# A change to a kernel

A Trainium2 kernel in raw Bass. Each change is traced through the code before it is run; then its result is given, and at the end why.

## The inputs

From the reference program:

~~~python
D_MODEL = 1024
BATCH = 1
SEQ = 256
DEPTH = 1
M_HEADS = 4
M_HEAD_DIM = 128
M_WIDTH = M_HEADS * M_HEAD_DIM
M_CHUNK = 128
CONV_WIDTH = 4
N_HEADS = 8
N_KV_GROUPS = 2
N_REP = N_HEADS // N_KV_GROUPS
N_HEAD_DIM = 64
N_WIDTH = N_HEADS * N_HEAD_DIM
N_KV_WIDTH = N_KV_GROUPS * N_HEAD_DIM
CMP_BLOCK = 32
CMP_STRIDE = 16
CMP_HIDDEN = 2 * N_HEAD_DIM
SEL_BLOCK = 64
SEL_TOPK = 16
WINDOW = 512
NSA_Q_BLOCK = 64
REL_BUCKETS = 32
REL_MAX_DIST = 1024
N_BRANCH = 2
BRANCH_WIDTH = 512
D_FF = -(-8 * D_MODEL // (3 * 256)) * 256
RMS_EPS = 1e-6
BIG = 1e9
IN_SIZES = (M_WIDTH, M_WIDTH, M_WIDTH, M_WIDTH, M_HEADS, M_HEADS,
            N_WIDTH, 6 * N_KV_WIDTH, 3 * N_HEADS, N_BRANCH * D_MODEL)
D_IN_TOTAL = sum(IN_SIZES)
MEM_LEN = 256
EPS = 1e-6
GLA_HEADS = 4
GLA_DK = D_MODEL // 8
GLA_DV = D_MODEL // 4
GLA_GATE_RANK = 16
GLA_GATE_TEMP = 16.0
GLA_CHUNK = 64
DSA_HEADS = 8
DSA_KV_HEADS = 2
DSA_HEAD_DIM = 128
IDX_HEADS = 8
IDX_DIM = 64
IDX_TOPK_MAX = 256
Q_BLOCK = 128
def setup_inputs(seed=0):
    out = dict(first_inputs(seed))
    for name, value in second_inputs(seed + 1).items():
        if name != "x":
            out[name + "_2"] = value
    return out
def setup_inputs(seed=0):
    import zlib
    import numpy as np
    out = dict(_drawn_inputs(seed))
    spreads = {}
    factors = {'g_mlstm_head': 5.229,
     'g_mem_2': 8.0,
     'b_gla_a2_2': 3.368,
     'gla_norm_2': 45.553,
     'dsa_q_norm_2': 38.992,
     'dsa_k_norm_2': 35.07,
     'idx_k_norm_2': 19.335,
     'mem_q_norm_2': 8.0,
     'mem_k_norm_2': 8.0,
     'b_r1_2': 64.0,
     'b_r2_2': 48.096,
     'g_ffn_2': 8.0}
    for name, (base, spread) in spreads.items():
        noise = np.random.default_rng([zlib.crc32(name.encode()), seed]).standard_normal(out[name].shape)
        drawn = base * np.exp(spread * noise) if base else spread * noise
        out[name] = jnp.asarray(drawn.astype(out[name].dtype))
    for name, factor in factors.items():
        out[name] = (out[name] * factor).astype(out[name].dtype)
    return out
~~~

## The kernel

This version passes the check below. Parts that the changes do not touch are left out, as marked.

~~~python
from contextlib import ExitStack
import math
import numpy as np
import concourse.bass as bass
from concourse import mybir
F32 = mybir.dt.float32
F32R = mybir.dt.float32r
ALU = mybir.AluOpType
ACT = mybir.ActivationFunctionType
AX = mybir.AxisListType
P = 128
T = 256
TT = T // P
D = 1024
KT = D // P
# ... lines 16 to 19 left out
HI = 3
# ... lines 21 to 37 left out
GH, GK, GV, GRANK, GCHUNK = 4, 128, 256, 16, 64
# ... lines 39 to 45 left out
NGRP, PERG = 4, 4
# ... lines 47 to 75 left out
    after = (i[None, :] > i[:, None]).astype(f)
# ... lines 77 to 92 left out
class Count:
    def __init__(self, sem, plan):
        self.sem, self.plan, self.n = sem, plan, 0
    def did(self, *step):
        self.n += 1
        self.plan[step] = self.n
        return self.sem, 1
    def done(self, *step):
        return self.sem, self.plan.get(step, 1)
def program(nc, dram, out, plan):
# ... lines 103 to 121 left out
    ones_r = sb("ones_r", [P, P], F32R)
# ... lines 123 to 139 left out
    bank = [ctx.enter_context(nc.psum_tensor(f"bank{b}", [P, 512], F32)) for b in range(8)]
    def place(offset, name, shape, dtype=F32):
        with ExitStack() as into:
            if offset:
                sb("before_" + name, [P, offset // 4], into=into)
            return sb(name, shape, dtype, into=into)
# ... lines 146 to 161 left out
    KB = 1024
# ... lines 163 to 248 left out
    R_ = NGRP + NEXP
# ... lines 250 to 253 left out
    EIGHT = [8 * KB + 8448 + 4352 + 8 * KB * i + APART[i] for i in range(11)]
    mem = place(EIGHT[0], "mem", [P, TT, D])
    mkT = place(EIGHT[0], "mkT", [P, 8, T])
    cum = place(EIGHT[0], "cum", [P, GH, T])
    ex = place(EIGHT[0] + 4 * KB, "ex", [P, GH, T])
    EXTRA = EIGHT[10] + 8 * KB
    score = place(EXTRA, "score", [P, TT, T])
    pick = place(EXTRA + 2 * KB, "pick", [P, TT, T])
# ... lines 262 to 300 left out
    o_d_hi = place(EIGHT[10], "o_d_hi", [P, KT, T], F32R)
    ik_sq = place(EXTRA + 4 * KB, "ik_sq", [P, TT, IDIM])
    slot_no = place(9 * KB, "slot_no", [P, P])
    NT = NGRP + 1
    NU = NT * PERG
    ring_more = [place(EIGHT[i], f"ring{i}", [P, KT, SW]) for i in (0, 2, 8, 9)]
    w_lo_more = [place(EIGHT[i], f"w_lo{i}", [P, KT, SW], F32R) for i in (0, 2, 8, 9)]
    w_hi_more = [place(EIGHT[i] - 192, f"w_hi{i}", [P, KT, SW], F32R) for i in (7, 10)]
    x_hi = place(EIGHT[10], "x_hi", [P, TT, D], F32R)
    x_lo = place(EIGHT[7], "x_lo", [P, TT, D], F32R)
    xgs = [place(EIGHT[3 + 2 * i] - 192, "xgs_" + n, [P, KT, NGRP * P], F32R) for i, n in enumerate(("hi", "lo"))]
    xgo = [place(EIGHT[1] + 4 * KB * i, "xgo_" + n, [P, KT, P], F32R) for i, n in enumerate(("hi", "lo"))]
    y_rows = place(EXTRA, "y_rows", [P, D])
    y_back = place(EIGHT[3], "y_back", [P, TT, D])
    silued = [place(KB * i, f"silued{i}", [P, SW]) for i in range(2)]
    hidden = [place(2 * KB + KB * i, f"hidden{i}", [P, SW]) for i in range(2)]
    turned_h = [[place(4 * KB + 2 * KB * i + KB * j, f"turned_{n}{i}", [P, 2, P], F32R)
                 for j, n in enumerate(("hi", "lo"))] for i in range(2)]
    onehot = xT_hi[:, 0:5, :].rearrange("p a b -> p (a b)").rearrange("p (t g s) -> p t g s", t=TT, g=NT)
    onehotT = xT_lo[:, 0, :]
    GATHER_BANK = (4, 6, 7, 0, 1, 2, 5, 4)
    SCATTER_BANK = ((0, 1), (6, 7))
    def slots_of(g):
        return xgo if g == NGRP else [v[:, :, g * P:(g + 1) * P] for v in xgs]
    state = [state01[:, 0, :, :], state01[:, 1, :, :], state2[:, :, :]]
    sb("below_second", [P, (8 * KB + 8448) // 4], into=second_ctx)
    def two(name, shape, dtype=F32):
        return sb(name, shape, dtype, into=second_ctx)
    b_r = two("b_r", [P, NGRP + NEXP])
    iota4 = two("iota4", [P, 4])
    from4 = two("from4", [P, 4])
    scaled = two("scaled", [P, 3])
    s_head = {n: two("s_" + n, [P, c]) for n, c in (("mk", 8), ("ik", 2), ("mq", 8), ("gla", 8), ("dk", 4), ("dq", 16))}
    rl = two("rl", [P, TT, NGRP + NEXP])
    r_tmp = two("r_tmp", [P, TT, NEXP])
    r_key = two("r_key", [P, TT, 4])
    r_one = two("r_one", [P, 2, TT, 4])
    one_g = two("one_g", [P, TT, 4], F32R)
    r_el = two("r_el", [P, TT, 4])
# ... lines 340 to 345 stand in the diff
    over_g = two("over_g", [P, 1])
    over_i = two("over_i", [P, 1], mybir.dt.int32)
    row_i = two("row_i", [P, TT], mybir.dt.uint32)
    decay = two("decay", [P, GH, T // GCHUNK])
    narrow = two("narrow", [P, TT, NSMALL2])
    ik2 = two("ik2", [P, TT, 2, IDIM])
    ikT = two("ikT", [P, T])
    best = two("best", [P, TT, 8])
    smx = two("smx", [P, 2, 4])
    ssm = two("ssm", [P, 2, 4])
    second_ctx.close()
    ikw = narrow[:, :, GRANK:]
    loads = {n: sem("load_" + n) for n in ("x", "mix", "first", "ident", "const", "rows", "rows2", "broadcast", "rel", "small", "cmp", "broadcast2", "rev", "copies", "strip", "twice", "mem", "second",
# ... lines 359 to 377 left out
    moe_pe, moe_vec, moe_act, moe_pool = (count("moe_" + e) for e in ("pe", "vec", "act", "pool"))
# ... lines 379 to 407 left out
    MOE = SLAB["moe"]
    MOE_ORDER = []
    for u in range(NU):
        MOE_ORDER += [("first", u), ("second", u)] + ([("down", u - 2)] if u >= 2 else [])
    MOE_ORDER += [("down", NU - 2), ("down", NU - 1)]
    MOE_SLAB = {step: MOE + i for i, step in enumerate(MOE_ORDER)}
    for (step, u), slab in MOE_SLAB.items():
        if step != "down":
            LOADS[slab] = 2
    MORE_HI = 5
    SLOT = [s % RAW for s in range(MOE)] + [RAW + i % 8 if i % 8 < RAW else (MOE + i) % RAW for i in range(3 * NU)]
    FREED_BY = [s - RAW if s >= RAW else None for s in range(MOE)] + \
        [SLAB["o_dsa0"] if i < RAW else MOE + i - 2 * RAW for i in range(3 * NU)]
    HI_SLOT = [s % HI for s in range(MOE + HI)]
    for i in range(HI, 3 * NU):
        HI_SLOT.append(i if i < MORE_HI else HI_SLOT[MOE + i - MORE_HI])
    RAWS = [ring[:, r, :, :] for r in range(RAW)] + [v[:, :, :] for v in ring_more]
    LOWS = [w_lo[:, r, :, :] for r in range(RAW)] + [v[:, :, :] for v in w_lo_more]
    HIGHS = [w_hi[:, r, :, :] for r in range(HI)] + [v[:, :, :] for v in w_hi_more]
# ... lines 427 to 476 left out
            return bank[j]
        return bank[(4, 6)[z] + j % 2]
    split = {"hi": 0, "lo": 0}
    def halves(s):
        return (slice(0, KT // 2), slice(KT // 2, KT)) if s < MOE else (slice(0, KT),)
    def parts_of(s, n):
        return 2 * s + n + 1 if s < MOE else MOE + s + 1
    def high(act, end):
        for s in range(split["hi"], end):
            act.wait_ge(*loaded(s))
# ... lines 487 to 493 stand in the diff
                act.activation(HIGHS[HI_SLOT[s]][:, k, :], RAWS[SLOT[s]][:, k, :], ACT.Copy).then_inc(w_hi_ready, 1)
        split["hi"] = max(split["hi"], end)
    def low(vec, end):
        for s in range(split["lo"], end):
            for n, k in enumerate(halves(s)):
                vec.wait_ge(w_hi_ready, parts_of(s, n))
                vec.tensor_tensor(LOWS[SLOT[s]][:, k, :], RAWS[SLOT[s]][:, k, :], HIGHS[HI_SLOT[s]][:, k, :].bitcast(F32),
                                  ALU.subtract).then_inc(w_lo_ready, 1)
        split["lo"] = max(split["lo"], end)
    def split_hi(act, name, j=0):
        high(act, min(SLAB[name] + j + 1 + HI, SLABS))
    def split_lo(vec, name, j=0):
        low(vec, min(SLAB[name] + j + 1 + HI, SLABS))
# ... lines 507 to 520 left out
    def slab_rows(pe, s, operand, ready=None, out=None, start=0, end=KT, inside={}, columns=range(2)):
        for n in columns:
            for k in range(start, end):
                if n == 0 and k in inside:
                    inside[k]()
# ... lines 526 to 533 left out
    def slab_tokens(pe, s, operand, ready=None, steps=None, out=half):
        for t, k in steps or [(t, k) for t in range(TT) for k in range(KT)]:
# ... lines 536 to 539 left out
            ins = product(pe, out(s, t),
                          [([v[:, k, t * P:(t + 1) * P] for v in operand], [w[:, k, :] for w in w_parts(s)])],
                          k == 0 and (t == 0 or steps is None), k == KT - 1, skip_group_check=steps is not None)
        return ins
    def slab_wide(pe, s, operand, ready=None):
        for t in range(TT):
            if t and not SECOND[s] and s in BANKED and BANKED[s] + 1 >= 2:
                pe.wait_ge(bank_read[tokens_bank(s, t)], 2 * ((BANKED[s] + 1) // 2))
            for i in range(KT // 2):
# ... lines 549 to 553 left out
                ins = product(pe, bank[tokens_bank(s, t)][:, :],
                              [([v[:, k, t * P:(t + 1) * P] for v in operand],
                                [w.rearrange("p (k a) c -> p k (a c)", a=2)[:, i, :] for w in w_parts(s)])],
                              k == 0, k == KT - 1, skip_group_check=True)
# ... lines 558 to 574 left out
    def narrow_parts_lo(vec, name, src, parts):
        vec.wait_ge(*norm_act.done("narrow", name))
        vec.tensor_tensor(parts[:, :, 1, :], src[:, :, :], parts[:, :, 0, :].bitcast(F32), ALU.subtract)\
           .then_inc(*norm_vec.did("narrow", name))
    def narrow_product(pe, name, dst, parts, operand, n):
        pe.wait_ge(*norm_vec.done("narrow", name))
        for t in range(TT):
            for k in range(KT):
                x_hi, x_lo = (v[:, k, t * P:(t + 1) * P] for v in operand)
                pe.matmul(dst[:, t * 2 * n:(t + 1) * 2 * n], x_hi, parts[:, k, :, :], start=(k == 0), stop=False,
                          skip_group_check=True)
                ins = pe.matmul(dst[:, t * 2 * n:t * 2 * n + n], x_lo, parts[:, k, 0, :], start=False,
                                stop=(k == KT - 1), skip_group_check=True)
# ... lines 588 to 591 left out
    def norm_square(act, name, src, *ready, to=None):
        for w in ready:
            act.wait_ge(*w)
        for t in range(TT):
            act.activation(xn[:, t, :] if to is None else to[:, t, :], src[:, t, :], ACT.Square, accum_out=ss[:, t:t + 1])\
# ... lines 597 to 609 left out
    def norm_scale(vec, name, src, dst=None, meanwhile=None):
# ... lines 611 to 613 left out
        if meanwhile is not None:
            meanwhile()
        vec.wait_ge(*norm_pool.done("root", name))
        for t in range(TT):
            vec.tensor_scalar((xn if dst is None else dst)[:, t, :], src[:, t, :], ss[:, 2 + t:3 + t], None, ALU.mult)\
# ... lines 619 to 635 left out
    def turned_lo(vec, name, n, hi, lo, gain):
        for k in range(n):
            vec.wait_ge(*norm_act.done("gain", name, k | 1))
            vec.scalar_tensor_tensor(lo[:, k, :], bank[4 + k // 2][:, (k % 2) * T:(k % 2 + 1) * T], gain(k),
                                     hi[:, k, :].bitcast(F32), ALU.mult, ALU.subtract)\
# ... lines 641 to 789 left out
    def units_pe(pe, name, ready, before_last=None):
# ... lines 791 to 797 left out
        def down(e):
# ... lines 799 to 805 left out
            for b in range(4):
                t, c = b // 2, (b % 2) * 512
                ins = product(pe, bank[b][:, :],
                              [([h[:, m, t * P:(t + 1) * P] for h in (h_hi, h_lo)],
                                [w[:, m, c:c + 512] for w in (wh, wl)]) for m in range(2)], e == 0, e == n - 1,
                              skip_group_check=True)
# ... lines 812 to 839 left out
    def units_vec(vec, name, between=None, last=None):
# ... lines 841 to 970 left out
    def _(pool):
# ... lines 972 to 1026 left out
        pool.dma_start(dram["moe_rows"][NGRP * P:NGRP * P + 1, :], y_rows[0:1, :]).then_inc(loads["y_rows"], 16)
# ... lines 1028 to 1031 left out
        pool.wait_ge(slab_used, MOE_SLAB["second", NEXP - 1] + 1)
        pool.wait_ge(loads["y_rows"], 16 * (NGRP + 1))
# ... lines 1034 to 1038 left out
    def _(act):
# ... lines 1040 to 1436 left out
        load(small3[:, :, 0:NGRP], dram["w_r1_2"][0].rearrange("(k p) n -> p k n", p=P), "router")
        load(small3[:, :, NGRP:R_], dram["w_r2_2"][0].rearrange("(k p) n -> p k n", p=P), "router")
# ... lines 1439 to 1449 left out
        def raw_high(lo, hi):
            act.activation(x_hi[:, :, lo:hi], x[:, :, lo:hi], ACT.Copy).then_inc(*moe_act.did("x_hi", hi))
# ... lines 1452 to 1458 left out
        def raw_turned(j):
            act.wait_ge(*moe_pe.done("turn", j))
# ... lines 1461 to 1471 left out
        evicted(act, SLAB["out2"] + 2)
        raw_high(2 * SW, 3 * SW)
        squares(1, 2 * SW, 3 * SW)
        raw_turned(2)
        squares(2, 3 * SW, D)
        raw_high(3 * SW, D)
        split_hi(act, "out2", 3)
        act.wait_ge(*b2_vec.done("rl"))
        act.activation(r_tmp[:, :, 0:NGRP], r_tmp[:, :, 0:NGRP], ACT.Exp).then_inc(*b2_act.did("g_exp"))
        for k in range(KT):
# ... lines 1482 to 1487 stand in the diff
        def after(step, u):
            high(act, min(MOE_SLAB[step, u] + 1 + MORE_HI, SLABS))
        def hidden_high(u):
            act.wait_ge(*moe_pe.done("turned", u))
            act.activation(turned_h[u % 2][0][:, :, :], bank[2][:, 0:T].rearrange("p (m s) -> p m s", m=2), ACT.Copy)\
               .then_inc(*moe_act.did("h_hi", u))
        def result_rows(g):
            act.wait_ge(slab_used, MOE_SLAB["down", g * PERG + PERG - 1] + 1)
            act.wait_ge(loads["y_rows"], 16 * (g + 1))
            for c in range(2):
                act.activation(y_rows[:, c * 512:(c + 1) * 512], bank[4 + 2 * (g % 2) + c][:, :], ACT.Copy)\
                   .then_inc(*moe_act.did("y_rows", g, c))
        def result_high(g):
            for c in range(2):
                act.wait_ge(*(moe_pe.done("half_down") if c == 0 else (slab_used, MOE_SLAB["down", NU - 1] + 1)))
# ... lines 1503 to 1505 left out
        for u in range(NU):
            g = u // PERG
# ... lines 1508 to 1510 left out
            act.wait_ge(slab_used, MOE_SLAB["second", u] + 1)
            if u == 0:
                act.wait_ge(*moe_vec.done("weigh_s"))
            if u >= 2:
                act.wait_ge(*moe_vec.done("h", u - 2))
            act.activation(silued[u % 2][:, :], bank[u % 2][:, 0:SW], ACT.Silu, scale=weigh_s[:, g, 0:1])\
               .then_inc(*moe_act.did("silu", u))
            after("second", u)
            if u >= 2:
                after("down", u - 2)
                if (u - 2) % PERG == PERG - 1:
                    result_rows((u - 2) // PERG)
            if u == 1:
                for k in range(KT):
                    act.wait_ge(*moe_pe.done("gather_over"))
                    act.activation(xgo[0][:, k, :], bank[6 + k // 4][:, (k % 4) * P:(k % 4 + 1) * P], ACT.Copy,
                                   scale=col("g_ffn2", k)).then_inc(*moe_act.did("over", k))
            if u == 4:
                act.wait_ge(*moe_pe.done("onehotT"))
                act.activation(onehotT[:, :], bank[3][:, 0:T], ACT.Copy).then_inc(*moe_act.did("onehotT"))
        hidden_high(NU - 1)
        result_high(NGRP)
    @block.vector
    def _(vec):
        tt_, ts_, stt_ = vec.tensor_tensor, vec.tensor_scalar, vec.scalar_tensor_tensor
# ... lines 1536 to 1539 left out
        def first_low(k, n):
            vec.wait_ge(w_hi_ready, parts_of(0, n))
            tt_(LOWS[0][:, k, :], RAWS[0][:, k, :], HIGHS[0][:, k, :].bitcast(F32), ALU.subtract).then_inc(w_lo_ready, 1)
# ... lines 1543 to 1555 left out
        for k in range(KT):
# ... lines 1557 to 1559 left out
            stt_(xT_lo[:, k, :], mix_turned(k), cols_mix[:, k:k + 1], xT_hi[:, k, :].bitcast(F32), ALU.mult, ALU.subtract)\
# ... lines 1561 to 1570 left out
        low(vec, HI)
# ... lines 1572 to 1599 left out
        stt_(lf[:, :, :], fz[:, :, :], 0.0, fe[:, :, :], ALU.min, ALU.subtract).then_inc(*ml_vec.did("lf"))
# ... lines 1601 to 1608 left out
        tt_(cc[:, :, :], gate_in[:, :, 0:4], bc[:, 0, :, :], ALU.subtract).then_inc(*ml_vec.did("cc"))
# ... lines 1610 to 1634 left out
        tt_(w_st[:, 0, :], w_st[:, 0, :], m1[:, :], ALU.subtract).then_inc(*ml_vec.did("a0m"))
        tt_(w_st[:, 1, :], m1[:, :], mm[:, 1, :], ALU.subtract).then_inc(*ml_vec.did("s_inter"))
# ... lines 1637 to 1789 left out
        for k in range(4):
            vec.wait_ge(*ml_act.done("yT", k | 1))
            stt_(ysT_lo[:, k, :], bank[2 + k // 2][:, (k % 2) * T:(k % 2) * T + T], col("g_head", k),
                 ysT_hi[:, k, :].bitcast(F32), ALU.mult, ALU.subtract).then_inc(*ml_vec.did("yT", k))
        def nsa_low(tt):
            vec.wait_ge(*ns_act.done("yT", tt))
            tt_(ysT_lo[:, 4:8, tt * P:tt * P + P], bank[2 + tt][:, :].rearrange("p (h q) -> p h q", h=4),
                ysT_hi[:, 4:8, tt * P:tt * P + P].bitcast(F32), ALU.subtract).then_inc(*ns_vec.did("yT", tt))
        def weigh(u):
            tt, g, br = u // 4, u // 2 % 2, u % 2
            K = (tt + 1) * P
            l = lg_nsa(u)[:, :, 0:K]
            vec.wait_ge(*ns_act.done("exp", u))
            vec.reciprocal(sm[:, u % 2, :], sm[:, u % 2, :]).then_inc(*ns_vec.did("rs", u))
            vec.wait_ge(*ns_vec.done("rs", u))
            tt_(sm[:, u % 2, :].rearrange("p (o i) -> p o i", o=2), sm[:, u % 2, :].rearrange("p (o i) -> p o i", o=2),
                gates[:, tt, g * NREP:(g + 1) * NREP, 1 + br].rearrange("p (i o) -> p o i", o=2), ALU.mult)\
                .then_inc(*ns_vec.did("gs", u))
            vec.wait_ge(*ns_vec.done("gs", u))
            tt_(l, l, along(sm[:, u % 2, :], K), ALU.mult).then_inc(*ns_vec.did("p", u))
# ... lines 1810 to 1927 left out
        vec.wait_ge(loads["second"], 16 * 7)
# ... lines 1929 to 1935 left out
        def weigh(t):
            K = (t + 1) * P
            vec.wait_ge(*b2_vec.done("iw"))
            vec.wait_ge(*b2_act.done("relu", t))
            for h in range(IH):
                w = ikw[:, t, IDIM + h:IDIM + h + 1]
                if h == 0:
                    ts_(score[:, t, 0:K], relu[:, h, 0:K], w, None, ALU.mult).then_inc(*b2_vec.did("idx", t, h))
                    continue
                vec.wait_ge(*b2_vec.done("idx", t, h - 1))
                stt_(score[:, t, 0:K], relu[:, h, 0:K], w, score[:, t, 0:K], ALU.mult, ALU.add)\
                    .then_inc(*b2_vec.did("idx", t, h))
# ... lines 1948 to 1972 left out
        stt_(fl, fl, 0.0, fz_, ALU.min, ALU.subtract).then_inc(*b2_vec.did("la"))
# ... lines 1974 to 2007 left out
        def branch_out(i):
# ... lines 2009 to 2023 left out
            if branch == 2:
                vec.wait_ge(*b2_act.done("merged", j))
                tt_(merged_lo[:, 2 * j:2 * j + 2, :], mergedT[:, 2 * j:2 * j + 2, :],
                    merged_hi[:, 2 * j:2 * j + 2, :].bitcast(F32), ALU.subtract).then_inc(*b2_vec.did("merged_lo", j))
# ... lines 2028 to 2040 left out
        for n in range(3):
# ... lines 2042 to 2044 left out
            for h in range(GH):
                src = bank[2 + 2 * n + h // 2][:, (h % 2) * GV:(h % 2 + 1) * GV]
                step = b2_vec.did("state", n) if h == GH - 1 else b2_vec.did("state_", n, h)
                if n == 0:
                    vec.tensor_copy(state[n][:, h, :], src).then_inc(*step)
                else:
                    stt_(state[n][:, h, :], state[n - 1][:, h, :], decay[:, h, n:n + 1], src, ALU.mult, ALU.add)\
                        .then_inc(*step)
# ... lines 2053 to 2074 left out
        def dsa_low(tt, g):
            vec.wait_ge(*b2_act.done("o", "dsa", tt, g))
            tt_(o_d_lo[:, g * DREP:(g + 1) * DREP, tt * P:(tt + 1) * P],
                bank[2][:, :].rearrange("p (h q) -> p h q", h=4),
                o_d_hi[:, g * DREP:(g + 1) * DREP, tt * P:(tt + 1) * P].bitcast(F32), ALU.subtract)\
# ... lines 2080 to 2093 left out
        vec.tensor_copy(ones_r[:, :], ones[:, :]).then_inc(*moe_vec.did("ones_r"))
        def raw_low(lo, hi):
            vec.wait_ge(*moe_act.done("x_hi", hi))
            tt_(x_lo[:, :, lo:hi], x[:, :, lo:hi], x_hi[:, :, lo:hi].bitcast(F32), ALU.subtract)\
                .then_inc(*moe_vec.did("x_lo", hi))
# ... lines 2099 to 2114 left out
        def last_turned(t):
            vec.wait_ge(*moe_pe.done("turn", 3, t))
# ... lines 2117 to 2120 left out
        vec.wait_ge(*moe_pe.done("half_out"))
# ... lines 2122 to 2125 left out
        def then(ins):
            steps[0] += 1
            ins.then_inc(*b2_vec.did("route", steps[0]))
            vec.wait_ge(*b2_vec.done("route", steps[0]))
        vec.wait_ge(*moe_act.done("square", 1, TT - 1))
        then(tt_(ss[:, 0:2], ss[:, 0:2], ss[:, 4:6], ALU.add))
        then(ts_(ss[:, 0:2], ss[:, 0:2], 1.0 / D, EPS, ALU.mult, ALU.add))
# ... lines 2133 to 2140 left out
        vec.wait_ge(*moe_pe.done("router"))
# ... lines 2142 to 2146 left out
        then(ins)
        def first_best(value, best_, one):
            then(vec.tensor_reduce(best_, value, AX.X, ALU.max))
# ... lines 2150 to 2153 left out
            then(ins)
            then(vec.tensor_reduce(r_s[:, 7, :], r_key[:, :, :], AX.X, ALU.max))
            return tt_(one, r_key[:, :, :], along(r_s[:, 7, :], 4), ALU.is_equal)
        group = rl[:, :, 0:NGRP]
        first_best(group, r_s[:, 0, :], one_g[:, :, :]).then_inc(*b2_vec.did("one_g"))
        tt_(r_tmp[:, :, 0:NGRP], group, along(r_s[:, 0, :], NGRP), ALU.subtract).then_inc(*b2_vec.did("rl"))
        vec.wait_ge(*moe_pe.done("rank"))
        then(tt_(slot_key[:, :, 0:NGRP], bank[3][:, 0:TT * NGRP].rearrange("p (t g) -> p t g", t=TT),
                 one_g[:, :, :].bitcast(F32), ALU.mult))
        for t in range(TT):
            tt_(onehot[:, t, 0:NGRP, :], spread(slot_no[:, :], (0, NGRP), (1, P)), along(slot_key[:, t, 0:NGRP], P),
                ALU.is_equal).then_inc(*moe_vec.did("onehot", t))
        then(vec.tensor_reduce(slot_key[:, :, NGRP], slot_key[:, :, 0:NGRP], AX.X, ALU.add))
        then(ts_(slot_key[:, :, NGRP], slot_key[:, :, NGRP], -float(P), None, ALU.add))
        for t in range(TT):
            tt_(onehot[:, t, NGRP, :], slot_no[:, :], along(slot_key[:, t, NGRP:NT], P)[:, 0, :],
                ALU.is_equal).then_inc(*moe_vec.did("onehot_over", t))
        split_lo(vec, "out2", 3)
        def gather_low(k):
            vec.wait_ge(*moe_act.done("gather", k))
            stt_(xgs[1][:, k, :], bank[GATHER_BANK[k]][:, :], col("g_ffn2", k), xgs[0][:, k, :].bitcast(F32),
                 ALU.mult, ALU.subtract).then_inc(*moe_vec.did("gather", k))
        def of_group(t):
            then(tt_(r_tmp[:, t, :].rearrange("p (g e) -> p g e", g=NGRP),
                     rl[:, t, NGRP:].rearrange("p (g e) -> p g e", g=NGRP),
                     along(one_g[:, t, :].bitcast(F32), PERG), ALU.mult))
        vec.tensor_copy(weigh_r[:, :, 0], ss[:, 2:4]).then_inc(*moe_vec.did("root_r"))
        gather_low(0)
        vec.wait_ge(*b2_act.done("g_exp"))
        then(vec.tensor_reduce(r_s[:, 1, :], r_tmp[:, :, 0:NGRP], AX.X, ALU.add))
        gather_low(1)
        then(vec.reciprocal(r_s[:, 1, :], r_s[:, 1, :]))
# ... lines 2186 to 2190 left out
        then(vec.tensor_reduce(r_el[:, :, :], r_tmp[:, :, :].rearrange("p t (g e) -> p t e g", g=NGRP), AX.X, ALU.add))
        gather_low(5)
        then(first_best(r_el[:, :, :], r_s[:, 2, :], r_one[:, 0, :, :]))
        gather_low(6)
        then(stt_(r_el[:, :, :], r_one[:, 0, :, :], NEG, r_el[:, :, :], ALU.mult, ALU.add))
        gather_low(7)
        then(first_best(r_el[:, :, :], r_s[:, 3, :], r_one[:, 1, :, :]))
        tt_(r_s[:, 4, :], r_s[:, 3, :], r_s[:, 2, :], ALU.subtract).then_inc(*b2_vec.did("l2"))
        vec.wait_ge(*b2_act.done("e_exp"))
        then(ts_(r_s[:, 6, :], r_s[:, 5, :], 1.0, None, ALU.add))
        then(vec.reciprocal(r_s[:, 6, :], r_s[:, 6, :]))
        then(tt_(r_s[:, 6, :], r_s[:, 6, :], r_s[:, 1, :], ALU.mult))
# ... lines 2203 to 2213 stand in the diff
        then(vec.tensor_reduce(over_g[:, :], over[:, :], AX.X, ALU.add))
        vec.tensor_copy(over_i[:, :], over_g[:, :]).then_inc(*moe_vec.did("over_i"))
        def after(step, u):
            low(vec, min(MOE_SLAB[step, u] + 1 + MORE_HI, SLABS))
        def hidden_low(u):
            vec.wait_ge(*moe_act.done("h_hi", u))
            tt_(turned_h[u % 2][1][:, :, :], bank[2][:, 0:T].rearrange("p (m s) -> p m s", m=2),
                turned_h[u % 2][0][:, :, :].bitcast(F32), ALU.subtract).then_inc(*moe_vec.did("h_lo", u))
        def result_low(g):
            for c in range(2):
                vec.wait_ge(*moe_act.done("y_hi", g, c))
                hi, lo = (v[:, 4 * c:4 * c + 4, :] for v in slots_of(g))
                tt_(lo, bank[4 + 2 * (g % 2) + c][:, :].rearrange("p (k d) -> p k d", k=4), hi.bitcast(F32), ALU.subtract)\
                    .then_inc(*moe_vec.did("y_lo", g, c))
        def gate_up(u):
            vec.wait_ge(*moe_act.done("silu", u))
            stt_(hidden[u % 2][:, :], bank[u % 2][:, SW:2 * SW], weigh_u[:, u // PERG, u % PERG:u % PERG + 1],
                 silued[u % 2][:, :], ALU.mult, ALU.mult).then_inc(*moe_vec.did("h", u))
        low(vec, MOE + MORE_HI)
        gate_up(0)
        after("first", 0)
        after("second", 0)
        for u in range(1, NU):
# ... lines 2237 to 2239 left out
            after("second", u)
            if u >= 2:
                after("down", u - 2)
            if u == 2:
                for k in range(KT):
                    vec.wait_ge(*moe_act.done("over", k | 3))
                    stt_(xgo[1][:, k, :], bank[6 + k // 4][:, (k % 4) * P:(k % 4 + 1) * P], col("g_ffn2", k),
                         xgo[0][:, k, :].bitcast(F32), ALU.mult, ALU.subtract).then_inc(*moe_vec.did("over", k))
            if u == 4:
                then(tt_(r_key[:, :, :], one_g[:, :, :].bitcast(F32), spread(iota4[:, :], (0, TT), (1, 4)), ALU.mult))
                then(vec.tensor_reduce(r_s[:, 7, :], r_key[:, :, :], AX.X, ALU.add))
                then(stt_(r_s[:, 7, :], r_s[:, 7, :], float(P), slot_key[:, :, NGRP], ALU.mult, ALU.add))
                then(ts_(r_s[:, 7, :], r_s[:, 7, :], P - 1.0, None, ALU.add))
                then(ts_(r_s[:, 6, :], r_s[:, 7, :], -1.0, float(NGRP * P), ALU.mult, ALU.add))
                then(stt_(r_s[:, 6, :], slot_key[:, :, NGRP], 0.5, r_s[:, 6, :], ALU.is_gt, ALU.mult))
                then(tt_(r_s[:, 7, :], r_s[:, 7, :], r_s[:, 6, :], ALU.add))
# ... lines 2256 to 2260 left out
        result_low(NGRP)
        for c in range(2):
            for t in range(TT):
                vec.wait_ge(*moe_pe.done("scatter", t, c))
# ... lines 2265 to 2268 left out
    def _(pe):
        mm_ = pe.matmul
# ... lines 2271 to 2285 left out
        for k in range(KT):
# ... lines 2287 to 2289 left out
            for n in range(2):
                ins = product(pe, half(0, n), [([w[:, k, n * P:(n + 1) * P] for w in w_parts(0)], [v[:, k, :] for v in x_parts])],
                              k + n == 0, k == KT - 1, skip_group_check=True)
# ... lines 2293 to 2296 left out
        for k in range(KT):
            both = small1_parts[:, k:k + 2, :, :].rearrange("p k a n -> p (k a n)")
            for v in x_parts:
                ins = mm_(bank[4][:, 0:T], both, v[:, k, :], start=(k == 0 and v is xT_hi),
                          stop=(k == KT - 1 and v is xT_lo))
        ins.then_inc(*in1_pe.did("small_rows"))
        pe.wait_ge(loads["rel"], 16 * 3)
        mm_(bank[3][0:NH, 0:REV], rel[:, :], oh_rev[:, :], start=True, stop=True).then_inc(*setup_pe.did("rev"))
# ... lines 2305 to 2316 left out
        mm_(bank[4][:, 0:8], tri[:, :], lf[:, :, :].rearrange("p t h -> p (t h)"), start=True, stop=True)
        mm_(bank[4][:, 8:16], ones[:, :], lf[:, :, :].rearrange("p t h -> p (t h)"), start=True, stop=True)\
# ... lines 2319 to 2321 left out
        for c in range(TT):
            for h in range(MH):
                ins = mm_(bank[5 + c][:, h * P:(h + 1) * P], spread(cc[:, c, h:h + 1], (0, P)), ident[:, :],
# ... lines 2325 to 2328 left out
        for c in range(TT):
            pe.wait_ge(*ml_vec.done("masked", c))
            for h in range(MH):
                ins = mm_(bank[5 + c][:, h * P:(h + 1) * P], spread(mm[:, c, h:h + 1], (0, P)), ident[:, :],
# ... lines 2333 to 2341 left out
        for c, b in enumerate((4, 7)):
            for h in range(MH):
                ins = mm_(bank[b][:, h * P:(h + 1) * P], qk[:, 4 + h, c * P:(c + 1) * P], qk[:, h, c * P:(c + 1) * P],
# ... lines 2345 to 2349 left out
        for n in range(CMP_PAIRS):
            for j in range(2):
                ins = mm_(bank[3][compressed(j), 0:P], blk[:, j, n, :, :].rearrange("p g c -> p (g c)"),
# ... lines 2353 to 2365 left out
        mm_(bank[3][:, 0:NG * NCMP], w_cmp2k[:, :, :].rearrange("p a d -> p (a d)"), hid[:, 0, :],
# ... lines 2367 to 2485 left out
        def cover(u):
            s = SLAB["merge"] + FILL[u]
            slab_in(pe, s)
            slab_rows(pe, s, x_parts, inside={4 if u == 2 else 7: lambda: logits(u + 1)}).then_inc(slab_used, 1)
# ... lines 2490 to 2555 left out
        pe.wait_ge(loads["second"], 16 * 7)
# ... lines 2557 to 2608 left out
        for t in range(TT):
            for h in range(GH):
                ins = mm_(bank[6 + t][:, h * P:(h + 1) * P], ki[:, h, t * P:(t + 1) * P],
# ... lines 2612 to 2625 left out
        for n in range(3):
            lo = (n % 2) * GCHUNK
            for h in range(GH):
                ins = mm_(bank[2 + 2 * n + h // 2][:, (h % 2) * GV:(h % 2 + 1) * GV],
# ... lines 2630 to 2636 left out
        for t in range(TT):
            for h in range(GH):
                mm_(o_gla(t, h), att[:, t, h, :], gv[:, t, h * GV:(h + 1) * GV], start=(h % 2 == 0), stop=False,
                    skip_group_check=True)
        for chunks in ((1, 2), (3,)):
            for h in range(GH):
                for n in chunks:
                    t, c = n // 2, n % 2
                    ins = mm_(o_gla(t, h)[c * GCHUNK:(c + 1) * GCHUNK, :], gqk[:, h, n * GCHUNK:(n + 1) * GCHUNK],
                              state[n - 1][:, h, :], start=False, stop=(n != 2), skip_group_check=True)
# ... lines 2647 to 2679 left out
        for steps in (early, [(0, 6), (0, 7)] + [(1, k) for k in range(KT)]):
            for s in (SLAB["out2"], SLAB["out2"] + 1):
                if steps is early:
# ... lines 2683 to 2685 left out
                if steps is not early:
# ... lines 2687 to 2694 left out
        def raw_turn(j):
            evicted(pe, SLAB["out2"] + j)
            turn_raw(j, range(TT)).then_inc(*moe_pe.did("turn", j))
        def router(k, tokens=range(TT)):
            for t in tokens:
                pe.wait_ge(*(moe_act.done("xT", k) if k < KT - 2 else moe_vec.done("xT", k, t)))
                ins = mm_(bank[2 + t][:, 0:R_], xT_raw[:, k, t * P:(t + 1) * P], small3[:, k, :], start=(k == 0),
# ... lines 2702 to 2707 left out
        slab_tokens(pe, last, (merged_hi, merged_lo), None, [(0, k) for k in range(KT)], apart)\
            .then_inc(*moe_pe.did("half_out"))
# ... lines 2710 to 2714 left out
        turn_raw(3, (0,)).then_inc(*moe_pe.did("turn", 3, 0))
# ... lines 2716 to 2723 left out
        turn_raw(3, (1,)).then_inc(*moe_pe.did("turn", 3, 1))
        for k in range(6, KT):
            ins = router(k, (1,))
        ins.then_inc(*moe_pe.did("router"))
        pe.wait_ge(*b2_vec.done("one_g"))
        one0, one1 = (one_g[:, t, :] for t in range(TT))
        pe.wait_ge(*moe_vec.done("ones_r"))
        mm_(bank[3][:, 0:8], tri_r[:, :], one_g[:, :, :].rearrange("p t g -> p (t g)"), start=True, stop=False,
            skip_group_check=True)
        mm_(bank[3][:, 4:8], ones_r[:, :], one0, start=False, stop=True, skip_group_check=True)\
            .then_inc(*moe_pe.did("rank"))
        pe.wait_ge(*moe_vec.done("x_lo", D))
        def gathered(k, t):
            for v in (x_hi, x_lo):
                ins = mm_(bank[GATHER_BANK[k]][:, :], v[:, t, k * P:(k + 1) * P],
                          onehot[:, t, 0:NGRP, :].rearrange("p g s -> p (g s)"), start=(t == 0 and v is x_hi),
                          stop=(t == TT - 1 and v is x_lo))
            return ins
        pe.wait_ge(*moe_vec.done("onehot", 0))
        for k in range(2):
            gathered(k, 0)
        pe.wait_ge(*moe_vec.done("onehot", 1))
        for k in range(KT):
            if k == KT - 1:
                pe.wait_ge(*moe_vec.done("gather", 0))
            if k >= 2:
                gathered(k, 0)
            gathered(k, 1).then_inc(*moe_pe.did("gather", k))
        pe.wait_ge(*moe_vec.done("onehot_over", TT - 1))
# ... lines 2753 to 2767 stand in the diff
                              k == 0, k == KT - 1)
            ins.then_inc(slab_used, 1)
        def turn_hidden(u):
            pe.wait_ge(*moe_vec.done("h", u))
            pe.wait_ge(*(moe_vec.done("h_lo", u - 1) if u else moe_vec.done("gather", 4)))
            for m in range(2):
                ins = pe.transpose(bank[2][:, m * P:(m + 1) * P], hidden[u % 2][:, m * P:(m + 1) * P], ident[:, :])
            ins.then_inc(*moe_pe.did("turned", u))
        def tile_down(u):
            s = MOE_SLAB["down", u]
            slab_in(pe, s)
            g, e = u // PERG, u % PERG
            pe.wait_ge(*moe_vec.done("h_lo", u))
            if e == 0:
                pe.wait_ge(*(moe_act.done("y_rows", g - 2, 1) if g >= 2 else moe_vec.done("over", KT - 1) if g else
                             moe_vec.done("gather", KT - 1)))
            w = [v.rearrange("p (n a) c -> p n (a c)", n=2) for v in w_parts(s)]
            for c in range(2):
                ins = product(pe, bank[4 + 2 * (g % 2) + c][:, :],
                              [([v[:, m, :] for v in turned_h[u % 2]], [v[:, m, c * 512:(c + 1) * 512] for v in w])
                               for m in range(2)], e == 0, e == PERG - 1, skip_group_check=True)
                if u == NU - 1 and c == 0:
                    ins.then_inc(*moe_pe.did("half_down"))
            ins.then_inc(slab_used, 1)
        def scatter_overflow():
            for c in range(2):
                for t in range(TT):
                    dst = bank[SCATTER_BANK[t][c]][:, :].rearrange("p (k d) -> p k d", k=4)
                    if t == 0:
                        pe.wait_ge(*moe_vec.done("y_lo", NGRP, c))
                    for n, v in enumerate(xgo):
                        ins = mm_(dst, onehotT[:, t * P:(t + 1) * P], v[:, 4 * c:4 * c + 4, :], start=(n == 0), stop=(n == 1))
                    ins.then_inc(*moe_pe.did("scatter", t, c))
# ... lines 2801 to 2815 stand in the diff
                pe.wait_ge(*moe_vec.done("over_i"))
# ... lines 2817 to 2823 stand in the diff
        tile_down(NU - 2)
        tile_down(NU - 1)
        pe.wait_ge(*moe_act.done("onehotT"))
        scatter_overflow()
def kernel(**inputs):
    import concourse.bacc as bacc
    from concourse.bass_utils import run_bass_kernel_spmd
    arrays = {name: np.ascontiguousarray(a) for name, a in inputs.items()}
    arrays.update(constants())
    plan = {}
    for _ in range(2):
# ... lines 2835 to 2839 left out
        dram["moe_rows"] = nc.dram_tensor("moe_rows", [NGRP * P + 1, D], F32, kind="Internal").ap()
# ... lines 2841 to 2844 left out
~~~

## The check

Each version is built for the chip and then run in the instruction-level simulator with its race detector on. The run must end, and the outputs must be finite and agree with the reference within bounds. A version can fail by a data race, a semaphore race, a deadlock, NaN or inf, wrong values, a read of memory that it has not written, or a refusal by the build. The simulator fills memory that was never written with NaN and refuses most reads of bytes that still belong to an earlier tile.

## Change 1, to the kernel above

~~~diff
--- before.py
+++ after.py
@@ -340,6 +340,7 @@
     r_s = two("r_s", [P, 8, TT])
     slot_key = two("slot_key", [P, TT, NT])
     weigh_r = two("weigh_r", [P, TT, 1 + PERG])
+    weigh_p = two("weigh_p", [P, TT, 2, 1 + PERG], F32R)
     weigh_s = two("weigh_s", [P, NT, 1 + PERG])
     weigh_u = two("weigh_u", [P, NT, PERG])
     over = two("over", [P, NGRP])
@@ -487,7 +488,7 @@
             if HI <= s < MOE + HI:
                 act.wait_ge(slab_used, s - HI + 1)
             elif MOE + HI <= s < MOE + MORE_HI:
-                act.wait_ge(*moe_pe.done("gather", KT - 1))
+                act.wait_ge(*moe_pe.done("gather_over"))
             elif s >= HI:
                 act.wait_ge(slab_used, s - MORE_HI + 1)
             for k in halves(s):
@@ -1482,6 +1483,7 @@
             act.wait_ge(*moe_pe.done("gather", k))
             act.activation(xgs[0][:, k, :], bank[GATHER_BANK[k]][:, :], ACT.Copy, scale=col("g_ffn2", k))\
                .then_inc(*moe_act.did("gather", k))
+        high(act, MOE + HI + 1)
         act.wait_ge(*b2_vec.done("l2"))
         act.activation(r_s[:, 5, :], r_s[:, 4, :], ACT.Exp).then_inc(*b2_act.did("e_exp"))
         high(act, MOE + MORE_HI)
@@ -2203,11 +2205,16 @@
         then(tt_(r_s[:, 5, :], r_s[:, 5, :], r_s[:, 6, :], ALU.mult))
         then(tt_(r_one[:, 0, :, :], r_one[:, 0, :, :], along(r_s[:, 6, :], 4), ALU.mult))
         then(tt_(r_one[:, 1, :, :], r_one[:, 1, :, :], along(r_s[:, 5, :], 4), ALU.mult))
-        tt_(weigh_r[:, :, 1:], r_one[:, 0, :, :], r_one[:, 1, :, :], ALU.add).then_inc(*moe_vec.did("weigh_r"))
+        then(tt_(weigh_r[:, :, 1:], r_one[:, 0, :, :], r_one[:, 1, :, :], ALU.add))
+        then(vec.tensor_copy(weigh_p[:, :, 0, :], weigh_r[:, :, :]))
+        tt_(weigh_p[:, :, 1, :], weigh_r[:, :, :], weigh_p[:, :, 0, :].bitcast(F32), ALU.subtract)\
+            .then_inc(*moe_vec.did("weigh_r"))
         low(vec, MOE + HI + 1)
         vec.wait_ge(*moe_pe.done("weigh"))
-        vec.tensor_copy(weigh_s[:, :, :], bank[3][:, 16:16 + NT * NT].rearrange("p (g e) -> p g e", g=NT))\
-           .then_inc(*moe_vec.did("weigh_s"))
+        weighed = bank[3][:, 16:16 + NT * 2 * NT].rearrange("p (g a e) -> p g a e", g=NT, a=2)
+        vec.tensor_copy(weigh_s[:, :, :], weighed[:, :, 0, :]).then_inc(*moe_vec.did("weigh_s_hi"))
+        vec.wait_ge(*moe_vec.done("weigh_s_hi"))
+        tt_(weigh_s[:, :, :], weighed[:, :, 1, :], weigh_s[:, :, :], ALU.add).then_inc(*moe_vec.did("weigh_s"))
         vec.wait_ge(*moe_vec.done("weigh_s"))
         then(tt_(weigh_u[:, :, :], weigh_s[:, :, 1:], along(weigh_s[:, :, 0:1].rearrange("p g a -> p (g a)"), PERG), ALU.mult))
         then(stt_(over[:, :], bank[3][:, 8:8 + NGRP], P + 0.5, iota4[:, :], ALU.is_gt, ALU.mult))
@@ -2753,15 +2760,29 @@
         pe.wait_ge(*moe_vec.done("gather", 2))
         for k in range(KT):
             for t in range(TT):
-                ins = mm_(bank[6 + k // 4][:, (k % 4) * P:(k % 4 + 1) * P], x[:, t, k * P:(k + 1) * P],
-                          onehot[:, t, NGRP, :].bitcast(F32), start=(t == 0), stop=(t == TT - 1), skip_group_check=True)
+                for v in (x_hi, x_lo):
+                    ins = mm_(bank[6 + k // 4][:, (k % 4) * P:(k % 4 + 1) * P], v[:, t, k * P:(k + 1) * P],
+                              onehot[:, t, NGRP, :], start=(t == 0 and v is x_hi),
+                              stop=(t == TT - 1 and v is x_lo), skip_group_check=True)
         ins.then_inc(*moe_pe.did("gather_over"))
-        def tile_product(step, u):
+        def weigh():
+            pe.wait_ge(*moe_vec.done("weigh_r"))
+            mm_(bank[3][:, 8:12], ones_r[:, :], one0, start=True, stop=False, skip_group_check=True)
+            mm_(bank[3][:, 8:12], ones_r[:, :], one1, start=False, stop=True, skip_group_check=True)
+            for g in range(NT):
+                for t in range(TT):
+                    ins = mm_(bank[3][:, 16 + g * 2 * NT:16 + (g + 1) * 2 * NT], onehot[:, t, g, :],
+                              weigh_p[:, t, :, :].rearrange("p a e -> p (a e)"), start=(t == 0), stop=(t == TT - 1),
+                              skip_group_check=True)
+            ins.then_inc(*moe_pe.did("weigh"))
+        def tile_product(step, u, inside={}):
             s = MOE_SLAB[step, u]
             slab_in(pe, s)
             w = [v.rearrange("p (k a) f -> p k (a f)", a=2) for v in w_parts(s)]
             for i in range(KT // 2):
                 k = i + (KT // 2 if step == "second" else 0)
+                if i in inside:
+                    inside[i]()
                 if u == 0:
                     pe.wait_ge(*moe_vec.done("gather", k))
                 ins = product(pe, bank[u % 2][:, :], [([v[:, k, :] for v in slots_of(u // PERG)], [v[:, i, :] for v in w])],
@@ -2801,15 +2822,6 @@
         for u in range(NU):
             pe.wait_ge(*(moe_vec.done("h", u - 2) if u >= 2 else moe_vec.done("gather", 4 if u else 3)))
             tile_product("first", u)
-            if u == 0:
-                pe.wait_ge(*moe_vec.done("weigh_r"))
-                mm_(bank[3][:, 8:12], ones_r[:, :], one0, start=True, stop=False, skip_group_check=True)
-                mm_(bank[3][:, 8:12], ones_r[:, :], one1, start=False, stop=True, skip_group_check=True)
-                for g in range(NT):
-                    for t in range(TT):
-                        ins = mm_(bank[3][:, 16 + g * NT:16 + (g + 1) * NT], onehot[:, t, g, :].bitcast(F32),
-                                  weigh_r[:, t, :], start=(t == 0), stop=(t == TT - 1), skip_group_check=True)
-                ins.then_inc(*moe_pe.did("weigh"))
             if u:
                 turn_hidden(u - 1)
             if u == 4:
@@ -2817,7 +2829,7 @@
                 for t in range(TT):
                     ins = pe.transpose(bank[3][:, t * P:(t + 1) * P], onehot[:, t, NGRP, :].bitcast(F32), ident[:, :])
                 ins.then_inc(*moe_pe.did("onehotT"))
-            tile_product("second", u)
+            tile_product("second", u, {2: weigh} if u == 0 else {})
             if u >= 2:
                 tile_down(u - 2)
         turn_hidden(NU - 1)
~~~

### Trace

1. Hunks in diff order.
 - (a) `weigh_p` [P,2,2,5] F32R joins the `two(...)` run after `weigh_r`.
 - (b) In `high`, slabs MOE+3 and MOE+4 wait for `gather_over` instead of `gather`, KT-1.
 - (c) ACT gains `high(act, MOE + HI + 1)` before the `l2` wait.
 - (d) DVE splits `weigh_r` into `weigh_p` hi/lo. `weigh_s` becomes a copy plus an add from bank 3, columns 16:66.
 - (e) The overflow gather uses `x_hi`, `x_lo` and an F32R onehot in banks 6/7. `weigh()` is defined, and `tile_product` gains `inside`.
 - (f) The inline weigh block is removed. `weigh` runs at i=2 of `second`, u=0.

2. Hunk (b): which bytes do those slabs overwrite? HI=3 and MORE_HI=5, so `HI_SLOT` gives 3 and 4, which are `w_hi7` at `EIGHT[7] - 192` and `w_hi10` at `EIGHT[10] - 192`. `x_lo` is at EIGHT[7] and `x_hi` at EIGHT[10]. The overflow gather now reads both, so the old wait would have been too early. `gather_over` is incremented by the last of its 32 matmuls, and TensorE matmuls complete in program order, so this overwrite is ordered.

3. Hunk (c): can ACT stall for ever? It waits for `gather_over` before `e_exp`. PE reaches `gather_over` after `onehot_over` and `gather`, 2, both from DVE. DVE issues `gather_low(2)` before `gather_low(5)`, and ACT's gather loop precedes the new call. DVE's wait for `e_exp` comes later. Raw slab MOE+3 has i=3, and four extra raw buffers with `FREED_BY` of `o_dsa0` make it an early load if RAW is 4 (its definition is left out). No cycle appears.

4. Hunk (e), overflow gather. For k=0, t=0 `x_hi` starts; `x_lo`, then both parts of t=1, accumulate; the last stops. The next k starts other columns after this group closes, so its clearing of the bank's bits harms nothing: the Trainium skill, PSUM page, says the start flag clears bits over the whole bank and quadrants, not data. Banks 6 and 7 earlier held gathers 1 and 2. `moe_vec.done("gather", 2)` covers both DVE reads, and each waited for ACT's read. `x_lo` is covered by `moe_vec.done("x_lo", D)`, which itself followed `x_hi`.

5. Hunk (d): `tensor_copy(weigh_p[:, :, 0, :], weigh_r)` also reads column 0, written by the earlier copy marked `root_r`, and `then` waits only on `b2_vec`. Is that same-engine read ordered? `root_r` is counted on `moe_vec` before `gather`, 0. PE waits for `gather`, 2 on that counter before `gather_over`; ACT now waits for `gather_over` before `e_exp`; DVE waits for `e_exp` before this read. That chain orders it. Columns 1: are ordered by their own `then`, and the low-part subtraction follows the `then` around the high copy.

6. `weigh` output: g=0 writes 16:26 and g=4 writes 56:66. The DVE view is 5×2×5 = 50 columns from 16, which matches. Each g finishes t=0 and t=1 before the next start. Counts at 8:12 complete before 16:26 starts, and `over` still reads 8:12. The add takes one PSUM input and one SBUF input, which the PSUM page allows. `weigh_s_hi` is waited for before the in-place add. Operands onehot and `weigh_p` are both F32R.

7. Hunk (f): the removed block's only wait, `weigh_r`, moves into `weigh`. `second`, u=0 needs slab MOE+1, already in the range of `split_lo("out2", 3)`. DVE reaches `weigh_r` without anything later from PE; `gather_low(7)` precedes it. DVE then runs `low(MOE+HI+1)`, whose high half ACT has issued before `e_exp`. ACT's first Silu waits for `weigh_s`, as before. `gather_over` precedes `weigh` on `moe_pe` in both versions.

8. Hunk (a), space. The run starts at 8·KB+8448, and EIGHT[0] starts 4352 bytes later plus APART[0], whose line is left out. Raw bytes, with NEXP=16 and `narrow` 88 wide (16+64+8, from its indexing):
 - b_r to scaled 124, s_head 184, rl 160, r_tmp 128: 596.
 - r_key 32, r_one 64, one_g 32, r_el 32, r_s 64, slot_key 40, weigh_r 40: 900.
 - weigh_s 100, weigh_u 80, over to row_i 32, decay 64: 1176.
 - narrow 704, ik2 1024, ikT 1024, best 64, smx 32, ssm 32: 4056.
 
 Adding 80 gives 4136, under 4352 if tensors pack to the byte.

9. Does packing to the byte hold? Pool tiles are padded to 32 bytes per partition; whether `sbuf_tensor` does the same is not printed. Rounded to 32:
 - b_r 96, three small ones 96, s_head 224, rl 160, r_tmp 128: 704.
 - r_key 32, r_one 64, one_g 32, r_el 32, r_s 64, slot_key 64, weigh_r 64: 1056.
 - weigh_s 128, weigh_u 96, over/over_g/over_i/row_i 128, decay 64: 1472.
 - narrow 704, ik2 1024, ikT 1024, best 64, smx 32, ssm 32: 4352.
 
 The rounded total equals the constant exactly, strong evidence that the region was sized with 32-byte slots. `weigh_p` then takes 96, the total is 4448, and the constant is unchanged.

10. What would the overflow touch? `best` moves to 4320..4384, `smx` to 4384..4416, `ssm` to 4416..4448. With APART[0]=0, the second half of `best` and all of `smx` and `ssm` lie on the first 96 bytes of EIGHT[0], home of `mem`, `mkT`, `cum` and later `ring0`. `place` uses its own stacks, so overlap is not refused by construction. If top-k and softmax statistics are written while `cum` or `mkT` is live, no printed wait names that pair. Their uses are left out, as is APART.

11. Weighing. The synchronisation and bank changes close. The exposed point is the 96-byte shift into EIGHT[0]. If it lands, a new unordered overlap between DVE or ACT statistics and PE or ACT reads of EIGHT[0] is expected first, with corrupted values behind it. An APART[0] of at least 96, byte packing or disjoint lifetimes ordered by waits would let the version pass. The forecast leans towards a data race, with substantial doubt.

Verdict before the run: it fails with a data race (chance of passing: 45 in 100).

### Result

The version failed with a data race.

~~~text
RaceCondition: Single-core race (core 0)
WRITE(smx) without proper synchronization with prior op READ(mkT) which is PE instruction #3608, but this WRITE is only synchronized with PE instructions through #3607.
Prior Instruction I-8074 :  PE Matmult out=[dt.float32@bank6_set:[[512, 128], [1, 256]]] in=[dt.float32@mkT_set:[[2048, 128], [1, 256]], dt.float32@mqT_set+128:[[2048, 128], [1, 128]]] start_tensor_calc=True stop_tensor_calc=False tile_size=(128, 128) tile_position=(0, 0) 
Current Instruction I-3224 : DVE TensorReduce wait:S[second_pe]>=7 out=[dt.float32@smx_set:[[8, 128], [1, 2]]] in=[dt.float32@bank4_set:[[512, 128], [256, 2], [1, 256]]] op=AluOpType.max axis=AxisListType.X  update:S[second_vec]++1
~~~

## Trying a fix

Step 10 found this: the inserted `weigh_p` pushes `smx` onto the first bytes of EIGHT[0], where `mkT` lies. DVE's `TensorReduce` write to `smx`, ordered after PE instructions only through #3607, meets PE's `mkT` read #3608. The run must keep its old length, so `weigh_p` needs other bytes.

~~~diff
--- before.py
+++ after.py
@@ -341,5 +341,5 @@
     slot_key = two("slot_key", [P, TT, NT])
     weigh_r = two("weigh_r", [P, TT, 1 + PERG])
-    weigh_p = two("weigh_p", [P, TT, 2, 1 + PERG], F32R)
+    weigh_p = xT_lo[:, 0, 0:2 * TT * NT].rearrange("p (t a e) -> p t a e", t=TT, a=2)
     weigh_s = two("weigh_s", [P, NT, 1 + PERG])
     weigh_u = two("weigh_u", [P, NT, PERG])
~~~

The `two` run returns to its old length, so `smx` leaves `mkT`. The 20 columns fit inside `xT_lo[:, 0, :]`, already F32R. DVE writes them after the gathers; ACT overwrites them with `onehotT` only after PE has passed `weigh`. The risk is a left-out tensor sharing that slice while live, or a value or ordering fault of the change that the race hid. Both look unlikely. Chance of passing: 86 in 100.

The patched version passed the check.

The pass confirms that `weigh_p` can share bytes of `xT_lo[:, 0, :]`; the patched version was not run on a chip. The patch cures the fault, keeps every part of the change and adds no wait. That the slice is free there was a guess at left-out lines. "The run must keep its old length" is too strong: raising the 4352 in `EIGHT` would also separate the regions, though that was not run. No hunk was tested alone.

## Why change 1 failed

The deciding rule comes from the code's fixed offsets: the run of `two(...)` tensors has to end at or below `EIGHT[0]`, unless the lifetimes of the tensors that overlap are disjoint and waits order every use of the bytes that overlap. `place` does not refuse an overlap, so the build gives no warning. Before the change separate bytes protected the pair, so no wait was needed. A chip could be harmed: the overlap is physical, and the Trainium skill's architecture page calls unsynchronised access by two engines to the same memory a real hazard. Whether a chip would compute wrong logits from it was not tested.

The trace in hindsight. Steps 8 to 10 decided it, and their totals recount correctly. Step 9's 32-byte slots and step 10's `APART[0]` of 0 were guesses. The uses of `smx` and `mkT` stand in left-out lines. The message settles that the two overlap and that no order covers the pair; byte packing, which would end at 4136, fits it poorly. It does not settle whether `best` or `ssm` also collide: not run. Both return to their old places in the patched version too.

To carry over. When a tensor is added to a run of allocations that must fit below a hard-coded offset, add up the padded sizes against that constant and find which later tensors are pushed into the region above it.
